# A change to a kernel

A Trainium2 kernel in raw Bass. Each change is traced through the code before it is run; then its result is given, and at the end why.

## The inputs

From the reference program:

~~~python
D_MODEL = 1024
BATCH = 1
SEQ = 1024
DEPTH = 2
DEC_BATCH = 1
DEC_SEQ = 64
PAST_LEN = 512
CHUNK = 64
WIDTH_A = 512
WIDTH_B = 512
MIX_WIDTH = WIDTH_A + WIDTH_B
SSM_GROUP_CH = 16
SSM_GROUPS = WIDTH_A // SSM_GROUP_CH
SSM_STATE = 64
POOL_WINDOWS = (2, 4, 8, 16)
POOL_GROUPS = len(POOL_WINDOWS)
POOL_GROUP_CH = WIDTH_B // POOL_GROUPS
POOL_HIST = max(POOL_WINDOWS) - 1
D_FF = 4 * D_MODEL
RMS_EPS = 1e-5
DT_MIN = 1e-3
DT_MAX = 1e-1
kernel_name = "s5_pool_hybrid_stream_step"
_drawn_inputs = setup_inputs
def setup_inputs(seed: int = 0) -> dict:
    key = jax.random.key(seed)
    ks = jax.random.split(key, 24)
    f32 = jnp.float32
    nrm = lambda k, s, sc: jax.random.normal(k, s, f32) * sc
    n_idx = jnp.arange(SSM_STATE, dtype=f32)
    lam_re = -0.5 + 0.01 * jax.random.normal(ks[5], (DEPTH, SSM_GROUPS, SSM_STATE), f32)
    lam_im = math.pi * n_idx[None, None, :] + 0.01 * jax.random.normal(ks[6], (DEPTH, SSM_GROUPS, SSM_STATE), f32)
    log_dt = jax.random.uniform(ks[7], (DEPTH, SSM_GROUPS), f32, math.log(DT_MIN), math.log(DT_MAX))
    return {
        "x_prompt": nrm(ks[0], (BATCH, SEQ, D_MODEL), 1.0),
        "x_sample": nrm(ks[1], (DEC_BATCH, DEC_SEQ, D_MODEL), 1.0),
        "state_ssm_re": nrm(ks[2], (DEPTH, DEC_BATCH, SSM_GROUPS, SSM_STATE), 0.1),
        "state_ssm_im": nrm(ks[3], (DEPTH, DEC_BATCH, SSM_GROUPS, SSM_STATE), 0.1),
        "state_pool": nrm(ks[4], (DEPTH, DEC_BATCH, POOL_HIST, WIDTH_B), 1.0),
        "g_mix": 1.0 + nrm(ks[8], (DEPTH, D_MODEL), 0.02),
        "g_ffn": 1.0 + nrm(ks[9], (DEPTH, D_MODEL), 0.02),
        "w_in": nrm(ks[10], (DEPTH, D_MODEL, MIX_WIDTH), D_MODEL ** -0.5),
        "ssm_lambda_re": lam_re,
        "ssm_lambda_im": lam_im,
        "ssm_log_dt": log_dt,
        "ssm_b_re": nrm(ks[11], (DEPTH, SSM_GROUPS, SSM_STATE, SSM_GROUP_CH), (2 * SSM_GROUP_CH) ** -0.5),
        "ssm_b_im": nrm(ks[12], (DEPTH, SSM_GROUPS, SSM_STATE, SSM_GROUP_CH), (2 * SSM_GROUP_CH) ** -0.5),
        "ssm_c_re": nrm(ks[13], (DEPTH, SSM_GROUPS, SSM_GROUP_CH, SSM_STATE), (2 * SSM_STATE) ** -0.5),
        "ssm_c_im": nrm(ks[14], (DEPTH, SSM_GROUPS, SSM_GROUP_CH, SSM_STATE), (2 * SSM_STATE) ** -0.5),
        "ssm_d": nrm(ks[15], (DEPTH, WIDTH_A), 1.0),
        "w_glu": nrm(ks[16], (DEPTH, WIDTH_A, WIDTH_A), WIDTH_A ** -0.5),
        "w_pool": nrm(ks[17], (DEPTH, POOL_GROUPS, POOL_GROUP_CH, POOL_GROUP_CH), POOL_GROUP_CH ** -0.5),
        "pool_scale": 1.0 + nrm(ks[18], (DEPTH, WIDTH_B), 0.05),
        "w_out": nrm(ks[19], (DEPTH, MIX_WIDTH, D_MODEL), MIX_WIDTH ** -0.5),
        "w_ff1": nrm(ks[20], (DEPTH, D_MODEL, D_FF), D_MODEL ** -0.5),
        "w_ff2": nrm(ks[21], (DEPTH, D_FF, D_MODEL), D_FF ** -0.5),
        "g_final": 1.0 + nrm(ks[22], (D_MODEL,), 0.02),
    }
def setup_inputs(seed=0):
    import zlib
    import numpy as np
    out = dict(_drawn_inputs(seed))
    spreads = {}
    factors = {'ssm_lambda_re': 3.14, 'ssm_c_re': 3.127, 'ssm_c_im': 3.169, 'g_final': 2.815}
    for name, (base, spread) in spreads.items():
        noise = np.random.default_rng([zlib.crc32(name.encode()), seed]).standard_normal(out[name].shape)
        drawn = base * np.exp(spread * noise) if base else spread * noise
        out[name] = __import__('jax').numpy.asarray(drawn.astype(out[name].dtype))
    for name, factor in factors.items():
        out[name] = (out[name] * factor).astype(out[name].dtype)
    return out
~~~

## The kernel

This version passes the check below. Parts that the changes do not touch are left out, as marked.

~~~python
from contextlib import ExitStack
import numpy as np
import concourse.bass as bass
from concourse import mybir
F32 = mybir.dt.float32
F32R = mybir.dt.float32r
ALU = mybir.AluOpType
ACT = mybir.ActivationFunctionType
P = 128
DM = 1024
LAYERS = 2
SEQ, DSEQ = 1024, 64
BLK = 8
JP, JS = SEQ // BLK, DSEQ // BLK
J = JP + JS
JW = J + 1
T = BLK * J
KD = DM // P
KA = 4
DFF = 4 * DM
GROUPS, CH, ST = 32, 16, 64
GP = GROUPS // 2
EPS = 1e-5
CHUNKS = ((0, 3), (3, 6), (6, 8))
WIDE = 3 * J
B_WIN, B_WOB, B_GLU, B_WOA, B_FF = 0, 8, 12, 14, 18
# ... lines 27 to 33 stand in the diff
C_M = 48
C_BRE = C_M + NM * GP
C_BIM, C_CRE, C_CIM = C_BRE + 256, C_BRE + 512, C_BRE + 768
C_ID = C_BRE + 1024
C_HIST = C_ID + 128
C_RC = C_HIST + 64
NPP = C_RC + 64
L_FFN, L_NEXT, L_SCALE, NLP = 0, 8, 16, 20
# ... lines 42 to 48 left out
def small_numbers():
    order = []
# ... lines 51 to 54 left out
    def kernels(l, q):
        order.extend(("kernel", l, q, gl) for gl in range(2))
    def drives(l, q):
        order.extend(("drive", l, 4 * q + g) for g in range(4))
    sums(0)
    for t in range(2, 8):
        if 3 <= t < 7:
            drives(0, t - 3)
        if t < 6:
# ... lines 64 to 69 stand in the diff
        kernels(1, q)
# ... lines 71 to 76 stand in the diff
def hybrid_trunk(nc, x_in, w_blocks, w_pool, prep_in, gain0, layer_in, dstate_in,
                 y_out, pool_out, ssm_out):
    x_hist = nc.dram_tensor("x_kept", (KD, P, T), F32, kind="Internal").ap()
# ... lines 80 to 85 left out
    SM = small_numbers()
    with ExitStack() as ctx:
        base = ((nc.sbuf_base + 31) // 32) * 32
        words = (nc.sbuf_usable_end - base) // 4
        def at(name, offset, shape, dt=F32):
            assert offset + int(np.prod(shape[1:])) <= words, name
            return nc.alloc_sbuf_tensor_at(name, list(shape), dt, offset=base + 4 * offset)
        def sem(name):
            return ctx.enter_context(nc.semaphore(name))
        x = at("x", 0, [P, KD, T])
        ub = at("ub", 0, [P, KA, BLK, J + 4])
        s0 = at("pool_s0", 4480, [P, BLK, J + 4])
# ... lines 98 to 103 stand in the diff
        decay = at("decay_rows", 7424, [P, 4, 2, JW])
        xq0 = at("x_quarter_0", 0, [P, 2, 4, BLK, CH])
# ... lines 106 to 113 stand in the diff
        ghi = at("hidden_high", G, [P, KA, T], F32R)
        glo = at("hidden_low", G + 4352, [P, KA, T], F32R)
        ublk = at("u_blocks", G, [P, GROUPS, J])
        w = at("states", G + 4352, [P, GP, 2, JW])
        ya = at("y_a", G + 4352, [P, KA, T])
        yah = at("y_a_high", G, [P, KA, T], F32R)
        yal = at("y_a_low", G + 4352, [P, KA, T], F32R)
# ... lines 121 to 166 left out
        R = E + 8704
        raw = at("w_raw", R, [P, 2, 1024])
        whi = at("w_high", R + 2048, [P, 2, 1024], F32R)
        wlo = at("w_low", R + 4096, [P, 2, 1024], F32R)
# ... lines 171 to 177 left out
        S = A + 3264
        ones = at("ones", S, [P, P])
        g0 = at("gain_0", S + 128, [P, KD])
        lp = at("layer_params", S + 136, [P, NLP])
# ... lines 182 to 185 left out
        ps = [ctx.enter_context(nc.psum_tensor(f"tile{i}", [P, 3, 512], F32)) for i in range(2)]
        sm = [ctx.enter_context(nc.psum_tensor(f"small{i}", [P, 512], F32)) for i in range(2)]
        raw_landed = [sem(f"raw_landed{i}") for i in range(2)]
        whi_made = sem("whi_made")
        wlo_made = sem("wlo_made")
        tile_done = sem("tile_done")
        tile_free = sem("tile_free")
        small_done = sem("small_done")
        small_free = sem("small_free")
        carry_done = sem("carry_done")
        carry_free = sem("carry_free")
        const_in = sem("const_in")
        x_in_s = [sem(f"x_in{i}") for i in range(KD)]
        sq_made = sem("sq_made")
# ... lines 200 to 210 left out
        lp_in = sem("lp_in")
        ph_in = sem("ph_in")
        wp_in = sem("wp_in")
# ... lines 214 to 228 left out
        ua_made = sem("ua_made")
        ua_out = sem("ua_out")
        ublk_in = [sem(f"ublk_in{i}") for i in range(4)]
# ... lines 232 to 238 stand in the diff
        scan_v = sem("scan_v")
        decay_made = sem("decay_made")
        st_v = sem("st_v")
# ... lines 242 to 257 left out
        def f32(ap):
            return ap.bitcast(F32)
        def halves(tile, flat, also=()):
            yield (tile[:, 0:2, 0:WIDE], flat[:, 0:2 * WIDE].rearrange("p (c n) -> p c n", c=2),
                   *(a[:, 0:2 * WIDE].rearrange("p (c n) -> p c n", c=2) for a in also))
            yield (tile[:, 2, 0:2 * J], flat[:, 2 * WIDE:T], *(a[:, 2 * WIDE:T] for a in also))
        class Steps:
            def __init__(self, eng, semaphore):
                self.eng, self.sem, self.n = eng, semaphore, 0
            def __call__(self, ins):
                ins.then_inc(self.sem, 1)
# ... lines 269 to 272 left out
        def ff1_tile(l, cc, m):
            return l * NT + T_FF + 12 * cc + m
        def ff2_tile(l, cc, m):
            return l * NT + T_FF + 12 * cc + KA + m
        def ff_block(l, cc, n):
            return l * NB + B_FF + 8 * cc + n
        def w_parts(b):
            hi, lo = (whi_last, wlo_last) if b >= LAYERS * NB - 2 else (whi, wlo)
            return hi[:, b % 2, :], lo[:, b % 2, :]
        def last_tile(i):
# ... lines 283 to 288 stand in the diff
        def _(sp):
            def fetch(b):
                l, n = divmod(b, NB)
                if b > 1:
                    sp.wait_ge(wlo_made, b - 1)
                cc, n = divmod(n - B_FF, 8)
                if cc < 0 or n < KA:
                    src = w_blocks[b if cc < 0 else l * NB + B_FF + 16 * (cc // 2) + KA * (cc % 2) + n]
                    sp.dma_start(raw[:, b % 2, :], src).then_inc(raw_landed[b % 2], 16)
                else:
                    m = l * NB + B_FF + 16 * (cc // 2) + KD + 2 * (n - KA)
                    cols = slice(512 * (cc % 2), 512 * (cc % 2) + 512)
                    sp.dma_start(raw[:, b % 2, :].rearrange("p (a n) -> p a n", a=2),
                                 w_blocks[m:m + 2, :, cols].rearrange("a p n -> p a n")
                                 ).then_inc(raw_landed[b % 2], 16)
# ... lines 304 to 319 left out
            def load_more(l):
                sp.dma_start(prep_of[l].pp[:, C_BRE:], prep_in[l, :, C_BRE:C_HIST]).then_inc(bc_in, 16)
                sp.dma_start(dd[:, :], dstate_in[l]).then_inc(dd_in, 16)
            sp.dma_start(g0[:, :], gain0).then_inc(const_in, 16)
            sp.dma_start(prep_of[0].pp[:, 0:C_BRE], prep_in[0, :, 0:C_BRE]).then_inc(pp_in, 16)
# ... lines 325 to 327 left out
            for l in range(LAYERS):
                LB, LT = l * NB, l * NT
                for b in range(2, B_FF + 2):
                    if 4 <= b < 8:
                        store_u(l, b - 4)
                    fetch(LB + b)
                    if b == 3:
# ... lines 335 to 347 stand in the diff
                    if LB + b < LAYERS * NB:
                        fetch(LB + b)
                    if l == 0 and b == B_FF + 2:
                        sp.wait_ge(zlo_made, KA)
                        sp.wait_ge(st_v, 4)
                        load_prep(1)
                    if l == 0 and b == B_FF + 8 * 7 + 3:
                        sp.wait_ge(rot_out, 16)
                        sp.wait_ge(bt_out, 64)
                        sp.wait_ge(cy_out, 256)
                        sp.wait_ge(k_out, 256)
                        sp.dma_start(rot[:, :, :, :, :].rearrange("p h i g j -> p (h i g j)"), rot_dram).then_inc(rot_in, 16)
                        sp.dma_start(bt_all[:, :, :, :], bt_dram).then_inc(bt_in, 16)
# ... lines 361 to 367 left out
        def _(pe):
            def products(tile, slot, col, k, xh, xl, first, last):
                for n, (wt, xt) in enumerate(((whi, xh), (whi, xl), (wlo, xh))):
                    lhs = wt[:, slot, col * P:(col + 1) * P]
                    for c, (a, b) in enumerate(CHUNKS):
                        mm = pe.matmul(ps[tile][:, c, 0:(b - a) * J], lhs, xt[:, k, a * J:b * J],
                                       start=(first and n == 0), stop=(last and n == 2))
                return mm
            def product(tile, slot, col0, n_k, xh, xl, ready=None, backwards=False):
                order = list(range(n_k))[::-1] if backwards else list(range(n_k))
                for k in order:
                    if ready:
                        ready(k)
                    mm = products(tile, slot, col0 + k, k, xh, xl, k == order[0], k == order[-1])
                mm.then_inc(tile_done, 1)
            def tile_at(n):
                pe.wait_ge(tile_free, n + 1)
            def block_at(b):
                pe.wait_ge(wlo_made, b + 1)
            def small_at(n):
                pe.wait_ge(small_free, n + 1)
                return sm[n % 2]
# ... lines 390 to 398 left out
            def turns(l, q):
                d = prep_of[l]
                pe.wait_ge(x_quart, l * 4 + q + 1)
                for ri in range(2):
                    out = small_at(SM["turn", l, q, ri])
                    for g in range(4):
                        mm = pe.transpose(out[:, g * P:(g + 1) * P],
# ... lines 406 to 408 left out
            def kernels(l, q):
# ... lines 410 to 412 left out
                for g in range(4):
                    for ri, b in enumerate((d.bbr, d.bbi)):
                        for gl in range(2):
                            rows = slice(ST * gl, ST * gl + ST)
                            mm = pe.matmul(outs[gl][0:CH, g * P:(g + 1) * P], b[rows, 4 * q + g, :],
# ... lines 418 to 421 left out
            def drives(l, q):
                pe.wait_ge(ublk_in[q], 16 * BLK * (l + 1))
                if l == 0:
                    pe.wait_ge(small_free, SM["turn", 0, q, 1] + 1 + 2)
                elif q == 0:
                    pe.wait_ge(bt_in, 16)
                for g in range(4):
                    n = SM["drive", l, 4 * q + g]
                    out = small_at(n)
                    bt = stage0[:, g] if l == 0 else bt_all[:, 4 * q + g]
                    for ri in range(2):
                        for gl in range(2):
                            mm = pe.matmul(out[ST * gl:ST * gl + ST, ri * J:(ri + 1) * J],
                                           bt[:, ri, ST * gl:ST * gl + ST],
                                           ublk[:, 2 * (4 * q + g) + gl, :], start=True, stop=True)
                    mm.then_inc(small_done, 1)
# ... lines 438 to 443 stand in the diff
                    tile_at(1)
                    for k in range(KD):
# ... lines 446 to 449 left out
                        mm = products(0, 0, k, k, hhi, hlo, k == 0, k == KD - 1)
                        if k == KD - 1:
                            mm.then_inc(tile_done, 1)
# ... lines 453 to 457 left out
                    products(1, 1, KD - 1, KD - 1, hhi, hlo, False, True).then_inc(tile_done, 1)
                if l == 0:
                    first_tiles()
                for t in range(0 if l else 2, KD):
# ... lines 462 to 472 left out
                    if l == 0:
                        if 3 <= t < 7:
                            drives(0, t - 3)
# ... lines 476 to 508 stand in the diff
                    for u in range(4 * q, 4 * q + 4, 2):
                        for gl in range(2):
                            if u:
                                pe.wait_ge(carry_free, l * GP + u + gl - 1)
                            for i in range(2):
                                pe.matmul(sm[gl][:, i * J:(i + 1) * J], kin[:, 2 * (u + i) + gl, :],
                                          ublk[:, 2 * (u + i) + gl, :], start=(i == 0), stop=False)
                        for i in range(2):
                            for ri in range(2):
                                for gl in range(2):
                                    rows = slice(ST * gl, ST * gl + ST)
                                    mm = pe.matmul(sm[gl][:, i * J:(i + 1) * J], cy[rows, u + i, ri, :],
# ... lines 521 to 551 stand in the diff
                    for k in range(KA - 1):
                        if n == 0:
                            pe.wait_ge(zlo_made, l * KA + k + 1)
                        products(n, 0, KA * n + k, k, zhi, zlo, k == 0, False)
                pe.wait_ge(zlo_made, l * KA + KA)
                for n in range(2):
                    products(n, 0, KA * n + KA - 1, KA - 1, zhi, zlo, False, True).then_inc(tile_done, 1)
                for n in range(2, KA):
                    half_tile(B_GLU, T_GLU, n, zhi, zlo)
                for n in range(KD):
                    half_tile(B_WOA, T_WOA, n, yah, yal, None if n else lambda k: pe.wait_ge(ya_made, l * KA + k + 1))
                pe.wait_ge(carry_free, l * GP + GP)
# ... lines 564 to 605 left out
            def last_products(i, ks):
                _, m, cols, out = last_tile(i)
                wh, wl = w_parts(ff_block(1, NC - 1, KA + m // 2))
                for k in ks:
                    lhs = slice((KA * (m % 2) + k) * P, (KA * (m % 2) + k + 1) * P)
                    for n, (wt, xt) in enumerate(((wh, ghi), (wh, glo), (wl, ghi))):
                        mm = pe.matmul(out, wt[:, lhs], xt[:, k, cols],
# ... lines 613 to 627 left out
            for i in range(4, 3 * KD):
                if i >= 6:
                    pe.wait_ge(last_free, i - 5)
                if i < KD and i % 2 == 0:
                    block_at(ff_block(1, NC - 1, KA + i // 2))
# ... lines 633 to 635 left out
            last_sum(2)
        @block.scalar
# ... lines 638 to 643 stand in the diff
                if b < LAYERS * NB:
                    act.wait_ge(tile_done, last_tile + 1)
                    split_hi(b)
            def finish(m, phase, gain, keep):
# ... lines 648 to 650 left out
                act.activation(dst[:, :], x[:, m, :], ACT.Square).then_inc(sq_made, 1)
                if gain is not None:
                    act.activation(hhi[:, m, :], x[:, m, :], ACT.Copy, scale=gain[:, m:m + 1]).then_inc(hhi_made, 1)
                if keep is not None:
                    act.dma_start(keep, x[:, m, :]).then_inc(x_kept, 16)
            def roots(phase):
                for c, (a, b) in enumerate(CHUNKS):
                    n = SM["sum", phase, c]
                    act.wait_ge(small_done, n + 1)
                    act.activation(rms[:, a * J:b * J], sm[n % 2][:, 0:(b - a) * J], ACT.Sqrt,
                                   scale=1.0 / DM, bias=eps_col[:, :]).then_inc(small_free, 1)
# ... lines 662 to 675 left out
            def kernels(l, q):
# ... lines 677 to 681 left out
                for gl in range(2):
                    n = SM["kernel", l, q, gl]
                    act.wait_ge(small_done, n + 1)
                    act.activation(d.kst[:, gl, :, :], sm[n % 2][0:CH, :].rearrange("p (g n) -> p g n", n=P),
                                   ACT.Copy).then_inc(small_free, 1)
            def drives(l, q):
                for g in range(4 * q, 4 * q + 4):
                    n = SM["drive", l, g]
# ... lines 690 to 695 stand in the diff
                act.wait_ge(tables_made, l + 1)
                for a, b in ((1, JP), (JP + 1, JW)):
                    act.activation(decay[:, :, :, a:b],
                                   rmag[:, 4 * q:4 * q + 4].unsqueeze(2).unsqueeze(3).broadcast_to([P, 4, 2, b - a]),
                                   ACT.Copy).then_inc(decay_made, 1)
                if q == 0:
                    act.activation(decay[:, :, :, 0:JP + 1:JP],
                                   eps_col[:, :].unsqueeze(2).unsqueeze(3).broadcast_to([P, 4, 2, 2]),
                                   ACT.Copy, scale=0.0).then_inc(decay_made, 1)
# ... lines 705 to 719 left out
            for m in range(KD):
# ... lines 721 to 728 left out
                act.activation(((tr, ts)[m % 2] if m else rms)[:, :], x[:, m, :], ACT.Square).then_inc(sq_made, 1)
            act.wait_ge(ones_set, 1)
            def raw_tile(t):
                act.wait_ge(tile_done, t + 1)
                act.wait_ge(first_added, KD - 1)
                for pt_, out in halves(ps[t], (tr, ts)[t][:, :]):
                    ins = act.activation(out, pt_, ACT.Copy)
                ins.then_inc(tile_free, 1)
            for l in range(LAYERS):
                LB, LT = l * NB, l * NT
                for t in range(KD):
                    if l == 0 and t == 0:
                        roots(0)
                    if l == 0 and t < 2:
                        raw_tile(t)
                    ahead(LB + t + 2, LT + t)
                    if l and t == 0:
                        roots(2 * l)
                    if l == 0:
                        if 3 <= t < 7:
                            drives(0, t - 3)
                        if 2 <= t < 6:
# ... lines 751 to 756 stand in the diff
                        if t == 1:
                            act.wait_ge(x_kept, 16 * KD)
                            decays(1, 0)
                        if 2 <= t < 6:
# ... lines 761 to 776 stand in the diff
                    for u in range(4 * q, 4 * q + 4):
                        act.wait_ge(carry_done, l * GP + u + 1)
                        g = 2 * (u - u % 2) + u % 2
                        act.activation(ublk[:, g:g + 3:2, :], sm[u % 2][:, 0:2 * J].rearrange("p (n j) -> p n j", j=J),
                                       ACT.Copy).then_inc(carry_free, 1)
                    act.wait_ge(carry_free, l * GP + 4 * q + 4)
                    for tau in range(BLK):
                        act.dma_start(ya_dram[q * P:(q + 1) * P, tau, :].rearrange("(g c) j -> c g j", c=CH),
                                      ublk[CH * tau:CH * tau + CH, 8 * q:8 * q + 8, :]).then_inc(ya_out[q], 16)
# ... lines 786 to 788 left out
                def z(q):
                    act.wait_ge(gelu_made, l * KA + q + 1)
                    act.activation(zhi[:, q, :], ya[:, q, :], ACT.Copy).then_inc(z_made, 1)
                if l == 0:
# ... lines 793 to 796 left out
                    wob_ahead(1)
                    carried(1)
                    wob_ahead(2)
                    decays(0, 3)
                    gelus(0)
                    carried(2)
                    gelus(1)
                    carried(3)
                else:
                    decays(1, 3)
                    carried(0)
                    carried(1)
                    wob_ahead(0)
                    carried(2)
                    wob_ahead(1)
                    gelus(0)
                    carried(3)
                    gelus(1)
                    wob_ahead(2)
                act.wait_ge(st_v, l * 4 + 4)
                z(0)
                gelus(2)
                z(1)
                z(2)
                gelus(3)
                z(3)
                wob_ahead(3)
                for m in range(KA):
                    act.wait_ge(tile_done, LT + T_GLU + m + 1)
                    for pt_, out in halves(ps[m % 2], (tr, ts)[m % 2][:, :]):
                        ins = act.activation(out, pt_, ACT.Sigmoid)
                    ins.then_inc(sig_made, 1)
                    if m % 2:
                        ahead(LB + B_GLU + m // 2 + 2, LT + T_GLU + m)
                    act.wait_ge(tile_free, LT + T_GLU + m + 1 + 2)
                    act.activation(yah[:, m, :], ya[:, m, :], ACT.Copy).then_inc(yah_made, 1)
# ... lines 833 to 862 left out
            def last_roots(c):
# ... lines 864 to 866 left out
                act.activation(rms[:, a * J:b * J], sm[n % 2][:, 0:(b - a) * J], ACT.Sqrt,
                               scale=1.0 / DM, bias=eps_col[:, :]).then_inc(small_free, 1)
            for j in range(2):
                ahead(ff_block(1, NC - 1, KA + 2 + j), ff1_tile(1, NC - 1, KA - 1))
            for i in range(3 * KD):
                c, m, cols, _ = last_tile(i)
# ... lines 873 to 875 left out
                act.activation(((tr, ts)[m % 2] if m else rms)[:, cols], x[:, m, cols], ACT.Square).then_inc(sq_made, 1)
# ... lines 877 to 882 left out
        @block.vector
        def _(v):
            step = Steps(v, dve)
            v.sem_inc(tile_free, 2)
            def tt(out, a, b, op):
                step(v.tensor_tensor(out, a, b, op))
            def ttw(out, a, b, op):
# ... lines 890 to 895 stand in the diff
                    v.tensor_tensor(lo, raw[:, b % 2, :], f32(hi), ALU.subtract).then_inc(wlo_made, 1)
            def low_h(m, n, gain):
                v.wait_ge(hhi_made, n + 1)
                v.scalar_tensor_tensor(hlo[:, m, :], x[:, m, :], gain[:, m:m + 1], f32(hhi[:, m, :]),
                                       ALU.mult, ALU.subtract).then_inc(h_made, 1)
            def add_first(m):
                v.wait_ge(sq_made, m + 1)
# ... lines 903 to 905 left out
            def inverse(phase):
                for c, (a, b) in enumerate(CHUNKS):
                    v.wait_ge(small_free, SM["sum", phase, c] + 1 + 2)
# ... lines 909 to 1038 left out
            def carry_weights(l, q):
                d = prep_of[l]
                if q:
                    v.wait_ge(small_done, SM["kernel", l, q - 1, 1] + 1)
                    v.wait_ge(cy_out, 32 * (l * 4 + q))
                cr = d.pp[:, C_CRE:C_CRE + 256].rearrange("p (g c) -> p g c", c=CH)
                ci = d.pp[:, C_CIM:C_CIM + 256].rearrange("p (g c) -> p g c", c=CH)
                pr, pi = (t[:, BLK:2 * BLK + 1, 4 * q:4 * q + 4].rearrange("p m g -> p g m").unsqueeze(3)
                          .broadcast_to([P, 4, BLK + 1, CH]) for t in (d.pwr, d.pwi))
                t0, t1 = (d.pt[:, i, :].rearrange("p (g m c) -> p g m c", m=BLK + 1, c=CH) for i in range(2))
                ab = [[t[:, 4 * q:4 * q + 4, :].unsqueeze(2).broadcast_to([P, 4, BLK + 1, CH]) for t in pair]
                      for pair in ((cr, ci), (d.nci, cr))]
                step.wait()
                tt(t0, pr, ab[0][0], ALU.mult)
                tt(t1, pi, ab[0][1], ALU.mult)
                step.wait()
                tt(d.yq[:, 0, :, :, :], t0, t1, ALU.subtract)
                step.wait()
                tt(t0, pr, ab[1][0], ALU.mult)
                tt(t1, pi, ab[1][1], ALU.mult)
                step.wait()
                v.tensor_tensor(d.yq[:, 1, :, :, :], t0, t1, ALU.subtract).then_inc(y_quart, 1)
                v.wait_ge(y_quart, l * 4 + q + 1)
# ... lines 1062 to 1075 left out
            def pooled(l, k):
                step.wait()
                step(v.memset(s0[:, :, 0:1], 0.0))
                step(v.memset(s1[:, :, 0:1], 0.0))
                step.wait()
                src = ub[:, k, :, :]
                for n in range(k + 1):
                    d = 1 << n
                    dst = (s0, s1)[n % 2][:, :, :]
                    if d < BLK:
                        tt(dst[:, d:BLK, :], src[:, d:BLK, :], src[:, 0:BLK - d, :], ALU.add)
                    m = min(d, BLK)
                    tt(dst[:, 0:m, 1:J + 4], src[:, 0:m, 1:J + 4], src[:, BLK - m:BLK, 0:J + 3], ALU.add)
                    step.wait()
                    src = dst
                tt(src[:, :, 2:4], src[:, :, 2:4],
                   ph[:, 64 + 16 * k:64 + 16 * k + 16].rearrange("p (t j) -> p t j", j=2), ALU.mult)
                step.wait()
                v.scalar_tensor_tensor(ub[:, k, :, 2:J + 4], src[:, :, 2:J + 4], 0.5 ** (k + 1),
                                       ub[:, k, :, 2:J + 4], ALU.mult, ALU.subtract).then_inc(diff_made, 1)
                v.wait_ge(diff_made, l * KA + KA - k)
# ... lines 1097 to 1159 left out
            for l in range(LAYERS):
                LB, LT = l * NB, l * NT
                def win_a(t):
# ... lines 1163 to 1165 left out
                    for pt_, out, r in halves(ps[t % 2], (tr, ts)[t % 2][:, :], (rms[:, :],)):
                        ins = v.tensor_tensor(out, pt_, r, ALU.mult)
# ... lines 1168 to 1174 left out
                def win_b(t):
# ... lines 1176 to 1184 left out
                    for ch, (a, b) in (((0, 2), (0, 6)), ((2, 3), (6, 8))):
                        nt = (b - a) // (ch[1] - ch[0])
                        src = ps[t % 2][:, ch[0]:ch[1], 0:nt * J].rearrange("p c (t j) -> p c t j", j=J)
                        r = rms[:, a * J:b * J].rearrange("p (c t j) -> p c t j", t=nt, j=J)
                        dst = ub[:, k, a:b, :].rearrange("p (c t) j -> p c t j", t=nt)
                        for f, g in ((slice(0, JP), slice(2, JP + 2)), (slice(JP, J), slice(JP + 4, J + 4))):
                            ins = v.tensor_tensor(dst[:, :, :, g], src[:, :, :, f], r[:, :, :, f], ALU.mult)
                    ins.then_inc(tile_free, 1)
                    v.wait_ge(tile_free, LT + t + 1 + 2)
# ... lines 1194 to 1208 stand in the diff
                        ins = v.tensor_tensor(xt, pt_, xt, ALU.add)
# ... lines 1210 to 1215 stand in the diff
                if l == 0:
                    split_lo(2)
                    inverse(0)
                    first_u(0)
                    first_u(1)
                    split_lo(3)
                    drive_weights(0, 0)
                    carry_weights(0, 0)
# ... lines 1224 to 1233 left out
                    split_lo(6)
# ... lines 1235 to 1237 left out
                    rotations(0, 2)
                    split_lo(7)
                    carry_weights(0, 2)
# ... lines 1241 to 1280 stand in the diff
                    win_a(1)
                    win_a(2)
                    pre(1, 0)
# ... lines 1284 to 1289 left out
                    pooled(1, 3)
                    post(1, 1, scratch)
                    win_b(5)
                    pooled(1, 2)
                    pre(1, 2)
                    win_b(6)
# ... lines 1296 to 1313 stand in the diff
                    v.tensor_tensor(zlo[:, q, :], ya[:, q, :], f32(zhi[:, q, :]), ALU.subtract).then_inc(zlo_made, 1)
                wob(KD - 1)
                split_lo(LB + B_WOB + 3 + 2)
                for m in range(KA):
                    v.wait_ge(sig_made, l * KA + m + 1)
                    v.tensor_tensor(ya[:, m, :], ya[:, m, :], (tr, ts)[m % 2][:, :], ALU.mult).then_inc(tile_free, 1)
                    if m % 2:
                        split_lo(LB + B_GLU + m // 2 + 2)
                    v.wait_ge(yah_made, l * KA + m + 1)
                    v.tensor_tensor(yal[:, m, :], ya[:, m, :], f32(yah[:, m, :]), ALU.subtract).then_inc(ya_made, 1)
# ... lines 1324 to 1329 left out
                for cc in range(NC):
                    for m in range(KA):
                        n = ff1_tile(l, cc, m)
                        v.wait_ge(tile_done, n + 1)
                        for pt_, out, r in halves(ps[n % 2], tr[:, :], (rms[:, :],)):
                            ins = v.scalar_tensor_tensor(out, pt_, 0.0, r, ALU.max, ALU.mult)
# ... lines 1336 to 1396 left out
        def _(pool):
# ... lines 1398 to 1421 left out
            def carry_in(l, q):
                g = slice(4 * q, 4 * q + 4)
                pool.dma_start(cy[:, g, :, :], cy_dram[l, :, g, :, :]).then_inc(cy_in[q], 16)
                g = slice(8 * q, 8 * q + 8)
# ... lines 1426 to 1430 left out
                pool.wait_ge(ya_out[q], 16 * BLK * (l + 1))
                pool.dma_start(ya[:, q, :], ya_dram[q * P:(q + 1) * P].rearrange("a t j -> a (t j)")
                               ).then_inc(ya_in[q], 16)
# ... lines 1434 to 1439 stand in the diff
                pool.wait_ge(st_v, l * 4 + 4)
                pool.dma_start(ssm_out[l], fin[:, :, :, :].rearrange("p s r g -> p (s r g)")).then_inc(fin_out, 16)
            pool.wait_ge(zero_set, 1)
# ... lines 1443 to 1452 left out
            pool.wait_ge(tile_done, KD)
# ... lines 1454 to 1559 left out
~~~

## The check

Each version is built for the chip and then run in the instruction-level simulator with its race detector on. The run must end, and the outputs must be finite and agree with the reference within bounds. A version can fail by a data race, a semaphore race, a deadlock, NaN or inf, wrong values, a read of memory that it has not written, or a refusal by the build. The simulator fills memory that was never written with NaN and refuses most reads of bytes that still belong to an earlier tile.

## Change 1, to the kernel above

~~~diff
--- before.py
+++ after.py
@@ -27,7 +27,7 @@
 FFC = DFF // P // KD
 NC = 2 * FFC
 NB = B_FF + 2 * KD * FFC
-T_WIN, T_POOL, T_WOB, T_GLU, T_WOA, T_FF = 0, 8, 12, 20, 24, 32
+T_WIN, T_WOB, T_GLU, T_WOA, T_FF = 0, 8, 16, 20, 28
 NT = T_FF + NC * (KA + KD)
 NM = 17
 C_LRE, C_LIM, C_LDT = 0, 16, 32
@@ -64,6 +64,8 @@
             turns(0, t - 2)
         if t in KERNEL_AFTER:
             kernels(0, KERNEL_AFTER[t])
+        if t == 5:
+            order.append(("mix", 0))
     sums(1)
     for q in range(4):
         turns(1, q)
@@ -71,6 +73,7 @@
     sums(2)
     for q in range(4):
         drives(1, q)
+    order.append(("mix", 1))
     sums(3)
     sums(4)
     return {name: n for n, name in enumerate(order)}
@@ -98,6 +101,7 @@
         s1 = at("pool_s1", 5600, [P, BLK, J + 4])
         scratch = at("dve_products", 4480, [P, 4, 4 * J])
         wp = at("w_pool_sb", 6720, [P, KA, P])
+        ident = at("identity", 8520, [P, P])
         hist = at("hist_out", 7232, [P, KA, BLK, 2, 2])
         fin = at("final_states", 7360, [P, 2, 2, GP])
         stage0 = at("bt_stage_0", 7424, [P, 4, 2, P])
@@ -106,8 +110,8 @@
         H = KD * T
         hhi = at("h_high", H, [P, KD, T], F32R)
         hlo = at("h_low", 2 * H, [P, KD, T], F32R)
-        ybh = at("y_b_high", H, [P, KA, T], F32R)
-        ybl = at("y_b_low", H + 4352, [P, KA, T], F32R)
+        dhi = at("pooled_high", H, [P, KA, T], F32R)
+        dlo = at("pooled_low", H + 4352, [P, KA, T], F32R)
         cy = at("carry_weights", 2 * H, [P, GP, 2, P])
         kin = at("intra_weights", 2 * H + 4096, [P, GROUPS, P])
         G = 3 * H
@@ -232,7 +236,11 @@
         hist_made = sem("hist_made")
         hist_out_s = sem("hist_out_s")
         diff_made = sem("diff_made")
-        ybh_made = sem("ybh_made")
+        mix_step = sem("mix_step")
+        mix_made = sem("mix_made")
+        fold_done = sem("fold_done")
+        dhi_made = sem("dhi_made")
+        dlo_made = sem("dlo_made")
         x_back = [sem(f"x_back{i}") for i in range(KD)]
         cy_in = [sem(f"cy_in{i}") for i in range(4)]
         kin_in = [sem(f"kin_in{i}") for i in range(4)]
@@ -283,6 +291,15 @@
             c, m = divmod(i, KD)
             a, b = CHUNKS[c]
             return c, m, slice(a * J, b * J), ps[i % 6 // 3][:, i % 3, 0:(b - a) * J]
+        def fold_of(b):
+            l, n = divmod(b, NB)
+            return l * KA + n - B_WOB if B_WOB <= n < B_WOB + KA else None
+        def folded(slot, half):
+            return (sm[half][:, :].rearrange("p (k n m) -> p k n m", k=2, n=2),
+                    slot.rearrange("p (n k m) -> p k n m", n=2, k=KA)[:, 2 * half:2 * half + 2])
+        def no_gaps(k):
+            for f, g in ((slice(0, JP), slice(2, JP + 2)), (slice(JP, J), slice(JP + 4, J + 4))):
+                yield (lambda flat: flat[:, k, :].rearrange("p (t j) -> p t j", j=J)[:, :, f]), ub[:, k, :, g]
         PREP_CHUNKS = {cc: cc - 3 for cc in range(3, 7)}
         block = ctx.enter_context(nc.Block())
         @block.sync
@@ -335,13 +352,15 @@
                         sp.wait_ge(h_made, l * 16 + 8)
                         sp.dma_start(lp[:, :], layer_in[l]).then_inc(lp_in, 16)
                         sp.dma_start(ph[:, :], prep_in[l, :, C_HIST:NPP]).then_inc(ph_in, 16)
+                        sp.wait_ge(sq_made, 16 * l + 8)
                         if l:
                             sp.wait_ge(x_kept, 16 * KD)
                         sp.dma_start(wp[:, :, :].rearrange("p k d -> p (k d)"), w_pool[l]).then_inc(wp_in, 16)
+                        sp.dma_start(ident[:, :], prep_in[l, :, C_ID:C_ID + P]).then_inc(wp_in, 16)
                     if 4 <= b < 8:
                         turn_u(l, b - 4)
                     if b == B_WOB + 3:
-                        sp.wait_ge(tile_free, LT + T_POOL + KA + 2)
+                        sp.wait_ge(dlo_made, KA * (l + 1))
                         for m in range(6):
                             sp.dma_start(x[:, m, :], (x_in, x_hist)[l][m]).then_inc(x_back[m], 16)
                 for b in range(B_FF + 2, NB + 2):
@@ -438,6 +457,27 @@
             pe.wait_ge(ones_set, 1)
             for l in range(LAYERS):
                 LB, LT = l * NB, l * NT
+                def mixes():
+                    pe.wait_ge(wp_in, 32 * (l + 1))
+                    out = small_at(SM["mix", l])
+                    for k in range(KA):
+                        mm = pe.transpose(out[:, k * P:(k + 1) * P], wp[:, k, :], ident[:, :])
+                    mm.then_inc(small_done, 1)
+                def fold(i):
+                    b = LB + B_WOB + i
+                    pe.wait_ge(raw_landed[b % 2], 16 * (b // 2 + 1))
+                    if i == 0:
+                        pe.wait_ge(mix_made, l + 1)
+                        pe.wait_ge(small_free, (SM["kernel", 0, 2, 1], SM["mix", 1])[l] + 1 + 2)
+                    else:
+                        pe.wait_ge(wlo_made, b)
+                    if i == 1 and l == 0:
+                        pe.wait_ge(small_free, SM["kernel", 0, 3, 1] + 1 + 2)
+                    block = raw[:, b % 2, :].rearrange("p (n k m) -> p k n m", n=2, k=KA)
+                    for k in range(KA):
+                        mm = pe.matmul(folded(raw[:, b % 2, :], k // 2)[0][:, k % 2], wp[:, k, :], block[:, k],
+                                       start=True, stop=True)
+                    mm.then_inc(fold_done, 1)
                 def first_tiles():
                     block_at(0)
                     tile_at(0)
@@ -476,33 +516,41 @@
                         if 2 <= t < 6:
                             turns(0, t - 2)
                         if t in KERNEL_AFTER:
+                            if t == KD - 1:
+                                pe.wait_ge(wlo_made, LB + B_WOB + 1)
                             kernels(0, KERNEL_AFTER[t])
+                        if t == 5:
+                            mixes()
                     elif 2 <= t < 6:
                         drives(1, t - 2)
-                pe.wait_ge(wp_in, 16 * (l + 1))
-                for i in range(KA):
-                    k = KA - 1 - i
-                    tile_at(LT + T_POOL + i)
-                    pe.wait_ge(diff_made, l * KA + i + 1)
-                    for c, (a, b) in enumerate(CHUNKS):
-                        out = ps[i % 2][:, c, 0:(b - a) * J].rearrange("p (t j) -> p t j", j=J)
-                        pe.matmul(out[:, :, 0:JP], wp[:, k, :], ub[:, k, a:b, 2:2 + JP], start=True, stop=True)
-                        mm = pe.matmul(out[:, :, JP:J], wp[:, k, :], ub[:, k, a:b, JP + 4:J + 4],
-                                       start=True, stop=True)
-                    mm.then_inc(tile_done, 1)
+                        if t == 5:
+                            mixes()
+                    if t >= KD - 2:
+                        fold(t - (KD - 2))
                 def half_tile(b0, t0, n, xh, xl, ready=None, backwards=False):
                     if n % 2 == 0:
                         block_at(LB + b0 + n // 2)
                     tile_at(LT + t0 + n)
                     product(n % 2, n // 2 % 2, KA * (n % 2), KA, xh, xl, ready, backwards)
                 def wob(n):
-                    half_tile(B_WOB, T_WOB, n, ybh, ybl, None if n else
-                              lambda k: pe.wait_ge(tile_free, LT + T_POOL + KA - k + 2), True)
+                    half_tile(B_WOB, T_WOB, n, dhi, dlo)
+                def first_wobs():
+                    block_at(LB + B_WOB)
+                    for n in range(2):
+                        tile_at(LT + T_WOB + n)
+                        for k in range(KA - 1, 0, -1):
+                            if n == 0:
+                                pe.wait_ge(dlo_made, l * KA + KA - k)
+                            products(n, 0, KA * n + k, k, dhi, dlo, k == KA - 1, False)
+                    pe.wait_ge(dlo_made, l * KA + KA)
+                    for n in range(2):
+                        products(n, 0, KA * n, 0, dhi, dlo, False, True).then_inc(tile_done, 1)
                 def carry(q):
                     if q == 0:
                         pe.wait_ge(small_free, SM["drive", l, GP - 1] + 1 + 2)
                         if l == 0:
                             pe.wait_ge(small_free, SM["kernel", 0, 3, 1] + 1 + 2)
+                    pe.wait_ge(wlo_made, LB + B_WOB + (3, 3, 4, 4)[q])
                     pe.wait_ge(kin_in[q], 16 * BLK * (l + 1))
                     pe.wait_ge(cy_in[q], 16 * (l + 1))
                     pe.wait_ge(st_v, l * 4 + q + 1)
@@ -521,31 +569,26 @@
                                                    w[rows, u + i, ri, 0:J], start=False, stop=(i == 1 and ri == 1))
                                     if i == 1 and ri == 1:
                                         mm.then_inc(carry_done, 1)
+                first_wobs()
+                fold(2)
+                wob(2)
                 if l == 0:
-                    wob(0)
-                    wob(1)
-                    wob(2)
-                    carry(0)
                     wob(3)
-                    wob(4)
-                    carry(1)
-                    wob(5)
-                    carry(2)
-                    wob(6)
-                    carry(3)
+                carry(0)
+                if l == 1:
+                    wob(3)
+                wob(4)
+                pe.wait_ge(carry_free, l * GP + 4)
+                fold(3)
+                wob(5)
+                carry(1)
+                wob(6)
+                carry(2)
+                if l == 0:
                     wob(7)
-                else:
-                    carry(0)
-                    wob(0)
-                    carry(1)
-                    wob(1)
-                    wob(2)
-                    carry(2)
-                    wob(3)
-                    wob(4)
-                    carry(3)
-                    for n in range(5, 8):
-                        wob(n)
+                carry(3)
+                if l == 1:
+                    wob(7)
                 block_at(LB + B_GLU)
                 for n in range(2):
                     tile_at(LT + T_GLU + n)
@@ -638,6 +681,14 @@
         def _(act):
             act.sem_inc(small_free, 2)
             def split_hi(b):
+                i = fold_of(b)
+                if i is not None:
+                    act.wait_ge(fold_done, i + 1)
+                    for half in range(2):
+                        bank, part = folded(whi[:, b % 2, :], half)
+                        ins = act.activation(part, bank, ACT.Copy)
+                    ins.then_inc(whi_made, 1)
+                    return
                 act.wait_ge(raw_landed[b % 2], 16 * (b // 2 + 1))
                 act.activation(w_parts(b)[0], raw[:, b % 2, :], ACT.Copy).then_inc(whi_made, 1)
             def ahead(b, last_tile):
@@ -690,6 +741,16 @@
                     act.wait_ge(small_done, n + 1)
                     act.activation(w[:, g, :, 0:J], sm[n % 2][:, 0:2 * J].rearrange("p (r j) -> p r j", j=J),
                                    ACT.Copy).then_inc(small_free, 1)
+            def mixes(l):
+                act.wait_ge(lp_in, 16 * (l + 1))
+                n = SM["mix", l]
+                act.wait_ge(small_done, n + 1)
+                for k in range(KA):
+                    act.activation(wp[:, k, :], sm[n % 2][:, k * P:(k + 1) * P], ACT.Copy,
+                                   scale=lp[:, L_SCALE + k:L_SCALE + k + 1]).then_inc(mix_step, 1)
+                act.wait_ge(mix_step, KA * (l + 1))
+                act.sem_inc(small_free, 1)
+                act.sem_inc(mix_made, 1)
             def decays(l, q):
                 if l * 4 + q:
                     act.wait_ge(scan_v, l * 4 + q)
@@ -751,6 +812,8 @@
                             turns(0, t - 2)
                         if t in KERNEL_AFTER:
                             kernels(0, KERNEL_AFTER[t])
+                        if t == 5:
+                            mixes(0)
                         if t == 6:
                             decays(0, 0)
                     else:
@@ -761,16 +824,17 @@
                             drives(1, t - 2)
                         if 2 <= t < 4:
                             decays(1, t - 1)
+                        if t == 5:
+                            mixes(1)
                 act.wait_ge(hist_made, l * KA + KA)
                 act.dma_start(pool_out[l], hist[:, :, :, :, :].rearrange("p k t n j -> p (k t n j)")
                               ).then_inc(hist_out_s, 16)
-                act.wait_ge(lp_in, 16 * (l + 1))
                 for i in range(KA):
                     k = KA - 1 - i
-                    act.wait_ge(tile_done, LT + T_POOL + i + 1)
-                    for pt_, out in halves(ps[i % 2], ybh[:, k, :]):
-                        ins = act.activation(out, pt_, ACT.Copy, scale=lp[:, L_SCALE + k:L_SCALE + k + 1])
-                    ins.then_inc(ybh_made, 1)
+                    act.wait_ge(diff_made, l * KA + i + 1)
+                    for at_cols, frames in no_gaps(k):
+                        ins = act.activation(at_cols(dhi), frames, ACT.Copy)
+                    ins.then_inc(dhi_made, 1)
                 def wob_ahead(i):
                     ahead(LB + B_WOB + i + 2, LT + T_WOB + 2 * i + 1)
                 def carried(q):
@@ -890,6 +954,14 @@
                 step.wait()
                 tt(out, a, b, op)
             def split_lo(b):
+                if fold_of(b) is not None:
+                    v.wait_ge(whi_made, b + 1)
+                    for half in range(2):
+                        bank, part = folded(wlo[:, b % 2, :], half)
+                        _, high = folded(f32(whi[:, b % 2, :]), half)
+                        ins = v.tensor_tensor(part, bank, high, ALU.subtract)
+                    ins.then_inc(wlo_made, 1)
+                    return
                 if b < LAYERS * NB:
                     v.wait_ge(whi_made, b + 1)
                     hi, lo = w_parts(b)
@@ -1194,15 +1266,14 @@
                     for n, e in ((0, JP), (1, J + 2)):
                         ins = v.tensor_copy(hist[:, k, :, n, :], ub[:, k, :, e:e + 2])
                     ins.then_inc(hist_made, 1)
-                    if l:
+                    if l and t < KD - 1:
                         split_lo(LB + t + 2)
-                def y_b(i):
+                def pooled_low(i):
                     k = KA - 1 - i
-                    v.wait_ge(ybh_made, l * KA + i + 1)
-                    for pt_, out, hi in halves(ps[i % 2], ybl[:, k, :], (f32(ybh[:, k, :]),)):
-                        ins = v.scalar_tensor_tensor(out, pt_, lp[:, L_SCALE + k:L_SCALE + k + 1], hi,
-                                                     ALU.mult, ALU.subtract)
-                    ins.then_inc(tile_free, 1)
+                    v.wait_ge(dhi_made, l * KA + i + 1)
+                    for at_cols, frames in no_gaps(k):
+                        ins = v.tensor_tensor(at_cols(dlo), frames, f32(at_cols(dhi)), ALU.subtract)
+                    ins.then_inc(dlo_made, 1)
                 def add_to_x(n, m):
                     v.wait_ge(tile_done, n + 1)
                     for pt_, xt in halves(ps[n % 2], x[:, m, :]):
@@ -1210,6 +1281,8 @@
                     ins.then_inc(tile_free, 1)
                 def wob(m):
                     v.wait_ge(x_back[m], 16 * (l + 1))
+                    if m == 0:
+                        v.wait_ge(lp_in, 16 * (l + 1))
                     add_to_x(LT + T_WOB + m, m)
                     if m % 2 and m < 7:
                         split_lo(LB + B_WOB + m // 2 + 2)
@@ -1241,40 +1314,39 @@
                     fix_kernel(0, 1)
                     pooled(0, 3)
                     win_b(6)
+                    carry_weights(0, 3)
                     split_lo(8)
-                    carry_weights(0, 3)
                     pooled(0, 2)
                     fix_kernel(0, 2)
                     pooled(0, 1)
                     win_b(7)
-                    v.wait_ge(lp_in, 16)
-                    y_b(0)
+                    pooled_low(0)
+                    pooled_low(1)
+                    pooled_low(2)
+                    pooled(0, 0)
+                    pooled_low(3)
                     split_lo(9)
-                    pooled(0, 0)
-                    y_b(1)
                     fix_kernel(0, 3)
-                    y_b(2)
-                    y_b(3)
                     pre(0, 0, late)
+                    wob(0)
+                    wob(1)
                     scan(0, 0)
-                    wob(0)
                     post(0, 0)
-                    wob(1)
                     pre(0, 1, late)
+                    wob(2)
                     scan(0, 1)
-                    wob(2)
+                    wob(3)
                     post(0, 1)
-                    wob(3)
                     rotations(0, 3, late)
                     pre(0, 2, late)
+                    wob(4)
                     scan(0, 2)
-                    wob(4)
                     post(0, 2)
                     wob(5)
                     pre(0, 3, late)
                     scan(0, 3)
+                    wob(6)
                     post(0, 3)
-                    wob(6)
                 else:
                     inverse(2)
                     win_a(0)
@@ -1296,18 +1368,20 @@
                     pooled(1, 1)
                     scan(1, 2)
                     win_b(7)
-                    v.wait_ge(lp_in, 32)
-                    y_b(0)
+                    pooled_low(0)
+                    pooled_low(1)
+                    pooled_low(2)
                     pooled(1, 0)
-                    for i in range(1, KA):
-                        y_b(i)
+                    pooled_low(3)
+                    split_lo(LB + 9)
                     post(1, 2)
                     wob(0)
+                    wob(1)
                     pre(1, 3, late)
                     scan(1, 3)
-                    wob(1)
+                    wob(2)
                     post(1, 3)
-                    for m in range(2, KD - 1):
+                    for m in range(3, KD - 1):
                         wob(m)
                 for q in range(KA):
                     v.wait_ge(z_made, l * KA + q + 1)
@@ -1434,6 +1508,7 @@
             def x_last_back(l):
                 pool.wait_ge(hist_out_s, 16 * (l + 1))
                 pool.wait_ge(fin_out, 16 * (l + 1))
+                pool.wait_ge(fold_done, KA * (l + 1))
                 for m in range(6, KD):
                     pool.dma_start(x[:, m, :], (x_in, x_hist)[l][m]).then_inc(x_back[m], 16)
             def states_out(l):
~~~

### Trace

1. The hunks, in order.
- Tile numbering: T_POOL goes, T_WOB=8, T_GLU=16, T_WOA=20, T_FF=28.
- `small_numbers` gains ("mix", 0) at t=5 and ("mix", 1) after the layer 1 drives.
- SBUF: `ident` at 8520, 128 words. `dhi`/`dlo` replace `ybh`/`ybl` at H and H+4352.
- Semaphores: `mix_step`, `mix_made`, `fold_done`, `dhi_made`, `dlo_made`.
- Helpers: `fold_of`, `folded` (both `sm` banks), `no_gaps`.
- SP: a `sq_made` wait, the `ident` load on `wp_in`, and `dlo_made` before the x reload.
- PE: `mixes`, `fold`, `first_wobs`, a `wlo_made` wait before kernels at t=7 and in `carry`, and a new order of wob and carry.
- ACT: `split_hi` reads PSUM for fold blocks; `mixes`; `dhi` copies.
- DVE: `split_lo` reads PSUM for fold blocks; `pooled_low`; reordered schedule.
- Pool: `x_last_back` waits on `fold_done`.

2. Space of `ident`. J=136, T=1088, and x covers words 0..8703. `decay` is 4*2*137=1096 words at 7424, ending at 8520. `ident` is 8520..8647, within x[:, 7]. Does its load overwrite x still being read? The printed waits are h_made 16l+8 and sq_made 16l+8, plus x_kept in layer 1: the x[:, 7] readers of the norm phase. The later x reload waits on `fold_done` KA*(l+1), and the folds follow the transposes on PE. Those lines close it.

3. Algebra of the fold. The transpose puts output channel d on partitions, and ACT scales each partition by L_SCALE+k. `pe.matmul(..., wp[:, k, :], block[:, k])` yields sum over d of wp[c,d]*scale[d]*w[d,(n,m)]. `block[:, k]` is [128,2,128]; the destination `folded(...)[0][:, k % 2]` is also [128,2,128], 256 of 512 bank columns. Each k uses its own columns with start=True and nothing accumulates later, so clearing the bits does no harm. The write-back part maps (k n m) onto "p (n k m)", matching lhs column KA*(n%2)+k. Values agree.

4. Operand rules. ACT reads one PSUM bank per activation; `split_lo` has one PSUM input and one SBUF input. The Trainium skill's PSUM page allows at most one PSUM tensor input on VectorE, and this keeps to it.

5. `dhi` overlays the first half of `hhi`. Does ACT write it while PE still reads `hhi` for tile 7? ACT has passed `ahead(LB + 9, LT + 7)` first, which waits tile_done ≥ LT+8. Ordered by that wait. `dlo` follows `dhi_made`, so it inherits the order.

6. ACT `mixes` rewrites `wp` after small_done for the group of transposes. The free count is raised only after mix_step reaches 4(l+1), so the sequencer increment does not run ahead of the copies. PE waits mix_made before the first fold. Closed.

7. Now ACT's order at layer 0, t=6, against PE's. ACT runs, per t:
`ahead(LB + t + 2, LT + t)`, then `if 3 <= t < 7: drives(0, t - 3)`, then turns, kernels.
At t=6 this is `ahead(8, 6)`: it waits tile_done ≥ 7 and calls `split_hi(8)`. NB=82, so divmod(8, 82)=(0, 8); B_WOB=8 gives `fold_of(8)` = 0. The new branch executes `act.wait_ge(fold_done, 1)`. Who supplies that increment?

8. `fold_done` is raised only in PE `fold(i)`, called by `if t >= KD - 2: fold(t - (KD - 2))`, so `fold(0)` is at t=6, after `drives(0, 3)` and any kernels of that trip. Can PE get through `drives(0, 3)` while ACT stands in `split_hi(8)`? Let d = SM["drive", 0, 12]. The entry just before it is ("mix", 0) of t=5, number d-1. With every earlier entry freed, small_free = 2 + d.
- g=0: `small_at(d)` needs d+1; passes.
- g=1: `small_at(d+1)` needs d+2; passes.
- g=2: `small_at(d+2)` needs d+3; the value is d+2.
The increment to d+3 comes from ACT `drives(0, 3)`, whose copy carries `.then_inc(small_free, 1)`, and that call stands behind `ahead(8, 6)` in ACT's stream.

9. Could something else break the cycle? Is there an exit in `ahead`? Its guard is only `b < LAYERS * NB`, and 8 < 164. Could ACT take the drives first? The engine is in-order and a wait blocks what follows. Could another engine free those banks? The printed reader of the drive banks is ACT. Is block 8 already split at an earlier trip? t=5 handles 7, t=6 handles 8. The bodies from `for t in range(KD)` to the drives are printed in full on ACT, and PE's drives and folds are printed; the left-out PE lines 462 to 472 precede the drives and cannot move `fold(0)` ahead of them.

10. Earlier trips for comparison: t=5 handles block 7, an ordinary raw copy, so ACT reaches `drives(0, 2)`, the turns and `mixes(0)`. PE tile 6 itself raises tile_done to 7, so ACT really arrives at the fold wait. The cycle is ACT waits fold_done 1 ← PE `fold(0)` ← PE `drives(0, 3)` g=2 ← small_free d+3 ← ACT `drives(0, 3)`.

11. Layer 1: drives run at t=2..5 and the mix at t=5 on both engines, so at t=6 no small entry is pending before `fold(0)`. That layer would get through this point; only layer 0 has a drive quarter at t=6. Even without the drives, `fold(0)` in layer 0 waits small_free for ("kernel", 0, 2, 1); KERNEL_AFTER is left out, so whether that kernel is another link cannot be said.

12. The remaining places: PE kernels at t=7 wait wlo_made ≥ 9, DVE gives it in `split_lo(8)` after `carry_weights(0, 3)`, which waits on small_done of kernel 2 and cy_out. No independent cycle shows in the printed lines. `first_wobs` waits dlo_made 1..4 in the order `pooled_low` makes them.

13. Weighing: the algebra, space and overlays hold. The circular wait of steps 7 to 9 depends on fixed program order and counts only, so it is met on every schedule, in layer 0, before any output. The forecast is a deadlock between ACT at `wait_ge(fold_done, 1)` and PE at `small_at` for drive 14.

Verdict before the run: it deadlocks (chance of passing: 4 in 100).

### Result

The version deadlocked.

~~~text
DeadlockException: Deadlock detected!
simulate(): machine quiescent with 43 timeline(s) still parked — deadlock:
  core 0 I-1315: parked on SemWait { wait: SyncWait { sync_type: semaphore, id: 107, ant_name: Some("small_free"), wait_mode: sem_ge_imm, wait_value: Some(31), wait_reg: None }, receive_overhead_ns: 29 }
  core 0 I-13894: parked on SemWait { wait: SyncWait { sync_type: semaphore, id: 160, ant_name: Some("fold_done"), wait_mode: sem_ge_imm, wait_value: Some(1), wait_reg: None }, receive_overhead_ns: 8 }
[cut]
~~~

## Trying a fix

Step 8 found it: `small_free` 31 is drive number 30, g=2 of `drives(0, 3)`; `fold_done` 1 is `split_hi(8)`. ACT must free drives and kernels before either fold wait. Layer 1's carries, a bank guard and `wob(6)` before `post(0, 3)` repeat the slip. The message is cut.

~~~diff
--- before.py
+++ after.py
@@ -551,5 +551,5 @@
                         if l == 0:
                             pe.wait_ge(small_free, SM["kernel", 0, 3, 1] + 1 + 2)
-                    pe.wait_ge(wlo_made, LB + B_WOB + (3, 3, 4, 4)[q])
+                    pe.wait_ge(wlo_made, LB + B_WOB + (3, 4, 4, 4)[q])
                     pe.wait_ge(kin_in[q], 16 * BLK * (l + 1))
                     pe.wait_ge(cy_in[q], 16 * (l + 1))
@@ -803,5 +803,6 @@
                     if l == 0 and t < 2:
                         raw_tile(t)
-                    ahead(LB + t + 2, LT + t)
+                    if l or t < KD - 2:
+                        ahead(LB + t + 2, LT + t)
                     if l and t == 0:
                         roots(2 * l)
@@ -815,4 +816,6 @@
                         if t == 5:
                             mixes(0)
+                        if t >= KD - 2:
+                            ahead(LB + t + 2, LT + t)
                         if t == 6:
                             decays(0, 0)
@@ -837,5 +840,6 @@
                     ins.then_inc(dhi_made, 1)
                 def wob_ahead(i):
-                    ahead(LB + B_WOB + i + 2, LT + T_WOB + 2 * i + 1)
+                    if i:
+                        ahead(LB + B_WOB + i + 2, LT + T_WOB + 2 * i + 1)
                 def carried(q):
                     for u in range(4 * q, 4 * q + 4):
@@ -854,4 +858,5 @@
                     act.wait_ge(gelu_made, l * KA + q + 1)
                     act.activation(zhi[:, q, :], ya[:, q, :], ACT.Copy).then_inc(z_made, 1)
+                ahead(LB + B_WOB + 2, LT + T_WOB + 1)
                 if l == 0:
                     wob_ahead(0)
@@ -870,8 +875,7 @@
                     decays(1, 3)
                     carried(0)
+                    wob_ahead(1)
                     carried(1)
-                    wob_ahead(0)
                     carried(2)
-                    wob_ahead(1)
                     gelus(0)
                     carried(3)
@@ -1346,6 +1350,6 @@
                     pre(0, 3, late)
                     scan(0, 3)
+                    post(0, 3)
                     wob(6)
-                    post(0, 3)
                 else:
                     inverse(2)
~~~

ACT now frees drive quarter 3 and kernels 2 and 3 before waiting on folds 0 and 1. Block 10 is split before any carry, block 11 before `carry(1)`, so the later circles and the bank overlap close. The left-out layer 0 calls likely contain `wob_ahead(0)`, now empty; if block 10 is split there otherwise, counts break. `fix_kernel(0, 3)` now follows `dlo_made` 4 and may touch reloaded x words. That leaves moderate risk. Chance of passing: 66 in 100.

The patched version passed the check.

The pass confirms that the parked waits are gone, and the patch cures the cycle; it was not run on a chip. In layer 1, ACT now splits block 10 before `decays(1, 3)` and block 11 before `carried(1)`. "a bank guard" is a missing wait, not "the slip". The layer 0 call `wob_ahead(0)` is a context line of the patch, so it is certain that this call is the one made empty. That `post` raises `st_v` is inferred, since its body is left out; neither `wob(6)` nor any other hunk was tested alone.

## Why change 1 failed

The deciding rule is that each engine's instructions run in program order, and in the code each of the two missing increments has one supplier. The Trainium skill's PSUM page gives ScalarE a strict FIFO, and the waits precede matmuls that need the banks, so a chip would hang too (not run). Before the change `split_hi` waited only for `raw_landed`, which SP's loads raise, so it could stand before ACT's drives.

The trace in hindsight. Steps 7 to 9 decided it.

Step 12 is false: "No independent cycle shows in the printed lines". In layer 1, PE `carry(0)` waits `wlo_made` at LB + B_WOB + 3, so block LB + B_WOB + 2 must be split. ACT splits it in `wob_ahead(0)`, which stands after `carried(0)`, and `carried(0)` waits for the `carry_done` of that same carry. This cycle was not run, since layer 0 stopped first. The patched version keeps the wait and splits that block before any layer's carries are copied out.

Step 12 also missed a hazard in the banks: `fold(3)` fills both `sm` banks, and in layer 1 the wait of `carry(1)`, again 3, does not cover the split of that block. The patched version raises it to 4.

Step 12 also missed a likely cycle in layer 0. DVE `wob(6)` waits for `x_back[6]`, which Pool raises in `x_last_back` only after `fin_out`. The store that raises `fin_out` waits for `st_v` 4. If `post(0, 3)` gives that count, as its place suggests, it must not stand behind `wob(6)`. The patched version puts `post(0, 3)` first again, as before the change.

Step 11's doubt about kernel 2 is likely settled by d=28: four kernel entries before the drives of t=6 are quarters 0 and 1, which leaves quarter 2 for t=6 and quarter 3 for t=7. ACT's copy of kernel 2 then also stands behind `ahead(8, 6)`, so PE's wait in `fold(0)` is a second link. In the same way ACT's `ahead(9, 7)` waits for `fold(1)`, which waits for kernel 3, copied later in that trip: another cycle that step 12 missed, and the later `ahead` calls cure it.

To carry over. When a block's preparation on one engine begins to wait for a product of another engine, compare both program orders trip by trip in every layer, including each shared ring of small banks and each new wait on that preparation's count. After finding one cycle, run the same comparison on the other layer's branch.
